# A change to a kernel

A Trainium2 kernel in raw Bass. Each change is traced through the code before it is run; then its result is given, and at the end why.

## The inputs

From the reference program:

~~~python
D_MODEL = 2048
BATCH = 1
SEQ = 512
DEPTH = 2
DEC_BATCH = 8
DEC_SEQ = 1
PAST_LEN = 2048
PAGE_SIZE = 128
N_EVEN = (DEPTH + 1) // 2
N_ODD = DEPTH // 2
BRANCH = D_MODEL // 2
HA = 4
DVA = BRANCH // HA
DKA = DVA // 2
GLA_RANK = 16
GLA_TAU = 16.0
GLA_CHUNK = 64
HB = 4
DVB = BRANCH // HB
DKB = DVB // 2
RET_CHUNK = 128
ROPE_BASE = 10000.0
HC = 8
DC = BRANCH // HC
SB_BLOCK = 128
SB_OFFSET_NEAR = 4.0
SB_OFFSET_FAR = 10.0
DG = 8
DGC = BRANCH // DG
D_CHUNK = 128
RMS_EPS = 1e-6
EVEN_SIZES = (HA * DKA, HA * DKA, HA * DVA, GLA_RANK, HA * DVA, HB * DKB, HB * DKB, HB * DVB, HB * DVB)
ODD_SIZES = (HC * DC, HC * DC, HC * DC, HC * DC, BRANCH, BRANCH, BRANCH)
W_EVEN = HA * DVA + HB * DVB
W_ODD = HC * DC + BRANCH
kernel_name = 'hybrid_gla_retnet_stickbreak_chunkmlp_step'
~~~

The reference program's inputs, by name, type and shape:

~~~text
x_prompt: float32 [1, 512, 2048]
x_sample: float32 [8, 1, 2048]
state_gla: float32 [1, 8, 4, 128, 256]
state_ret: float32 [1, 8, 4, 128, 256]
cache_k: float32 [1, 160, 128, 8, 128]
cache_v: float32 [1, 160, 128, 8, 128]
page_table: int32 [8, 16]
c_prompt: float32 [1, 2048]
c_sample: float32 [8, 2048]
e_norm_g: float32 [1, 2048]
e_w_ada: float32 [1, 2048, 6144]
e_b_ada: float32 [1, 6144]
e_w_in: float32 [1, 2048, 6160]
e_w_a2: float32 [1, 16, 512]
e_b_a: float32 [1, 512]
e_gla_norm_g: float32 [1, 1024]
e_ret_norm_g: float32 [1, 1024]
e_w_out: float32 [1, 2048, 2048]
o_norm_g: float32 [1, 2048]
o_w_ada: float32 [1, 2048, 6144]
o_b_ada: float32 [1, 6144]
o_w_in: float32 [1, 2048, 7168]
o_q_norm_g: float32 [1, 128]
o_k_norm_g: float32 [1, 128]
o_sb_offset: float32 [1, 8]
o_v_norm_g: float32 [1, 1024]
o_w_s: float32 [1, 8, 128, 128]
o_b_s: float32 [1, 8, 128]
o_w_out: float32 [1, 2048, 2048]
~~~

## The kernel

This version passes the check below. Parts that the changes do not touch are left out, as marked.

~~~python
from contextlib import ExitStack
import numpy as np
import concourse.bass as bass
from concourse import mybir
F32 = mybir.dt.float32
F32R = mybir.dt.float32r
I32 = mybir.dt.int32
ALU = mybir.AluOpType
ACT = mybir.ActivationFunctionType
P = 128
D = 2048
KC = D // P
T = 512
NB = 8
N = T + NB
HALF = N // 2
# ... lines 17 to 22 left out
HC = 8
# ... lines 24 to 34 left out
T_RA, T_L0, T_OUT0, T_L1A, T_L1B, T_OUT1 = 0, 1, 49, 65, 81, 121
TILE, MOD = "tile", "mod"
# ... lines 37 to 39 left out
L1A_ORDER = [TILE] * 4
# ... lines 41 to 43 left out
SLOTS = {"ada0": [u % 5 for u in range(64)], "ra": [4, 0], "l0": ([1, 2, 3, 4, 0] * 2 + RING) * 2, "out0": RING,
         "l1a": RING * 2, "l1b": [1, 2, 3, 4, 0] * 2, "out1": RING}
ADA = [(16, 0), (0, 0), (16, 1), (0, 1), (16, 2), (0, 2), (16, 3), (0, 3)]
OUT_FIRST = [(0, 0), (1, 0), (0, 1), (1, 1)]
L0_TO, L1A_TO, L1B_TO = [0, 1, 3, 2, 4, 5], [0, 1, 2, 3], [0, 1, 3, 4, 2]
OUT1_FIRST = [(0, 1), (0, 0), (1, 0), (1, 1)]
# ... lines 50 to 56 stand in the diff
    c = {}
    c["ident"] = np.eye(P)
    t = np.arange(P)
    same = (t[:, None] // CH) == (t[None, :] // CH)
    mid = (t // CH) * CH + CH // 2 - 1
    upto = (same & (t[:, None] <= t[None, :])).astype(np.float64)
# ... lines 63 to 66 left out
        m, last = to_mid[:, n * CH], upto[:, n * CH + CH - 1]
# ... lines 68 to 74 left out
    pick = np.zeros((P, HC))
# ... lines 76 to 81 left out
    pos = np.concatenate([np.arange(T), np.full(NB, NPAGE * PAGE)]).astype(np.float32)
# ... lines 83 to 89 left out
    m, last = CH // 2, CH
# ... lines 91 to 98 left out
def build(nc, a, o, cst):
    ctx = ExitStack()
    with ctx:
        def sb(name, shape, dt=F32):
            return ctx.enter_context(nc.sbuf_tensor(name, shape, dt))
        sems = {}
        def s(name):
            if name not in sems:
                sems[name] = ctx.enter_context(nc.semaphore(name))
            return sems[name]
        xt_dram = nc.dram_tensor("xt_scratch", [P, KC, N], F32).ap()
        x1_dram = nc.dram_tensor("x1_scratch", [P, KC, N], F32).ap()
        q_dram = nc.dram_tensor("q_scratch", [NB, BR], F32).ap()
        v_dram = nc.dram_tensor("v_scratch", [NB, 256], F32).ap()
        act_hi = sb("act_hi", [P, KC, N], F32R)
        act_lo = sb("act_lo", [P, KC, N], F32R)
        wide = sb("wide", [P, KC, N])
# ... lines 116 to 123 left out
        per_head = sb("per_head", [P, 3, HC])
        cond = sb("cond", [P, KC, 9])
        arena = sb("arena", [P, 16600])
# ... lines 127 to 133 left out
        G = [region(N) for _ in range(6)]
        t0_at = used[0]
        tmp = [region(N) for _ in range(5)]
# ... lines 137 to 145 left out
        S = region(2 * 256).rearrange("p (n d) -> p n d", n=2)
# ... lines 147 to 149 left out
        srow0 = tmp[3][0:NB, 0:256]
        rows = arena[:, t0_at:t0_at + 6 * 256].rearrange("p (t d) -> p t d", t=6)
        q32, rs = region(32), region(6)
        def values(i, b):
            if not (isinstance(i, int) and i == 2 * HEADS - 1):
                return wide[:, 12:16, :].rearrange("p c n -> p (c n)")[:, 256 * b:256 * b + 256]
            if b < 4:
                return wide[:, 14:16, :].rearrange("p c n -> p (c n)")[:, 256 * b:256 * b + 256]
# ... lines 158 to 160 left out
        hs = G[5][:, 0:KC * NB].rearrange("p (c n) -> p c n", n=NB)
# ... lines 162 to 186 left out
        OS = region(64).rearrange("p (h b) -> p h b", h=HC)
        GS = region(64).rearrange("p (h b) -> p h b", h=HC)
        zs = [region(128), mod[0].rearrange("p c n -> p (c n)")[:, 248:376]]
        zsa = region(128)
        qcol, qrow = za[:, 0:64], za[0:64, 64:64 + P]
# ... lines 192 to 195 left out
        ptab = sb("ptab", [1, NB * NPAGE], I32)
        yrow = arena[0:NB, base:base + D]
        yo = [arena[:, base + D + 512 * n:base + D + 512 * n + 512] for n in range(2)]
        pt = [ctx.enter_context(nc.psum_tensor(f"pt{n}", [P, 2, 512], F32)) for n in range(2)]
# ... lines 200 to 204 left out
        for name, iters, order in (("ada0", 1, ADA_ORDER), ("ra", 1, [TILE]), ("l0", 8, L0_ORDER),
                                   ("out0", 8, OUT_ORDER), ("l1a", 4, L1A_ORDER), ("l1b", 8, L1B_ORDER),
                                   ("out1", 8, OUT_ORDER)):
            kinds = [k for k in order for _ in range(2)]
            loads = [k for k in (L0_LOADS if name == "l0" else order) for _ in range(2)]
# ... lines 210 to 235 left out
        def tile_no(name, i, u):
            return number(name, i, u, TILE)
# ... lines 238 to 274 left out
        def _(sp):
# ... lines 276 to 279 left out
            def load(name, i, u, src, turns):
                sl, _ = unit(name, i, u)
# ... lines 282 to 289 left out
            def load_tile(name, i, u, hh, w, col, turns=None):
                load(name, i, u, w[:, 8 * hh:8 * hh + 8, bass.ds(col, P)], turns)
            def load_mod(name, i, u, n, w, col, turns=None):
                load(name, i, u, w[:, 2 * n:2 * n + 2, bass.ds(col, 512)], turns)
            def weights(name, i, order, w_tile, tile_cols, mods=(), turns=None):
                seen = {TILE: 0, MOD: 0}
                for u in phases[name][3]:
                    kind = order[u // 2]
                    n = seen[kind]
                    seen[kind] += 1
                    if kind is TILE:
                        load_tile(name, i, u, n % 2, w_tile, tile_cols[n // 2], turns)
                    else:
                        w_mod, col = mods[n // 8]
                        load_mod(name, i, u, n % 8, w_mod, col, turns)
            v = {k: a[k][0].rearrange("(c p) n -> p c n", p=P)
                 for k in ("e_w_ada", "o_w_ada", "e_w_in", "o_w_in", "e_w_out", "o_w_out")}
# ... lines 307 to 331 left out
            for hh in range(2):
                load_tile("ra", 0, hh, hh, v["e_w_in"], E_RA)
# ... lines 334 to 340 left out
            def mods(i, gate0):
                b = (v["e_w_ada"], i * 512 + 2 * D) if gate0 else (v["o_w_ada"], i * 512 + (2 * D - 512 * HEADS))
                return (v["o_w_ada"], i * 512), b
            weights("l0", 0, L0_ORDER, v["e_w_in"], gla_cols(0), mods(0, True))
            with sp.Fori(1, HEADS) as i:
                weights("l0", i, L0_ORDER, v["e_w_in"], gla_cols(i), mods(i, True), (1, HEADS))
            with sp.Fori(HEADS, 2 * HEADS) as i:
                weights("l0", i, L0_ORDER, v["e_w_in"], ret_cols(i), mods(i, False), (HEADS, 2 * HEADS))
            for u, (t, hh) in enumerate(OUT_FIRST):
                load("out0", 0, u, v["e_w_out"][:, 8 * hh:8 * hh + 8, P * t:P * t + P], None)
            with sp.Fori(1, 8) as j:
# ... lines 352 to 358 stand in the diff
                col = (O_K, O_V, O_GD, O_U, O_G)[u // 2]
                load_tile("l1b", i, u, u % 2, v["o_w_in"], i * P + col, (1, 8))
            def out1_load(u):
                t, hh = OUT1_FIRST[u]
                load("out1", 0, u, v["o_w_out"][:, 8 * hh:8 * hh + 8, P * t:P * t + P], None)
# ... lines 364 to 396 left out
        def split_ahead(order, ahead):
            us = [u for u in range(2 * len(order)) if order[u // 2] is TILE]
            after = us + [2 * len(order) + x for x in ahead]
            return {u: after[k + 2] for k, u in enumerate(us) if k + 2 < len(after)}
        def goes_on(name, order, u):
            return order[u // 2] is TILE or (name == "l0" and u in (7, 21))
        def go_on(mix):
            if mix is not None:
                next(mix, None)
        def finish(mix):
            for _ in mix:
                pass
        FINE = (22, 23, 26, 27)
        def last_passed(rest, first, own):
            yield
            for n in range(8):
                if n != 2:
                    go_on(rest)
                yield
            for n in range(6):
                go_on(first)
                yield
            for n in range(3):
                go_on(own)
                yield
            yield
        def passed(rest, first):
            yield
            for n in range(8):
                if n != 2:
                    go_on(rest)
                yield
            for n in range(6):
                go_on(first)
                yield
        @block.tensor
        def _(pe):
# ... lines 434 to 438 left out
            def unit_ready(name, i, u):
                n = tile_no(name, i, u)
                pe.wait_ge(s("split_hi"), n + 1)
                pe.wait_ge(s("split_lo"), n + 1)
                return tile_no(name, i if isinstance(i, int) else 0, u) % 2
            def tile_unit(name, i, u, hh, par, stage, mix=None, turn_=None, part=(0, 8), half=None):
                b = unit_ready(name, i, u)
                turn_ = hh if turn_ is None else turn_
                for k in range(*part):
                    c, at = 8 * hh + k, 8 * turn_ + k
                    if stage is not None:
                        pe.wait_ge(s("act_ready"), 16 * stage + at + 1)
                    hi, lo = w_hi[:, b, P * k:P * k + P], w_lo[:, b, P * k:P * k + P]
                    for w, x in ((hi, act_hi), (hi, act_lo), (lo, act_hi)):
                        for h in range(2):
                            last = mm(pt[par][:, h, 0:HALF], w, x[:, c, HALF * h:HALF * h + HALF],
                                      start=(at == 0 and w is hi and x is act_hi), stop=(at == 15 and w is lo))
                    if k % 2 and k < 7:
                        go_on(mix)
                    if k == 3:
                        go_on(half)
                if part[1] == 8:
                    last.then_inc(s("pe_tile"), 1)
                go_on(mix)
# ... lines 463 to 468 left out
                    last = mm(bank[q:q + 9, :], cond[:, c, :], raw[:, sl, 512 * k:512 * k + 512],
                              start=(c < 4), stop=(c >= 12))
                last.then_inc(s("pe_mod"), 1)
            def mod_fold(g, bank):
                pe.wait_ge(s("mod_row"), g + 1)
# ... lines 474 to 484 stand in the diff
                            pe.wait_ge(s("evac"), tile0 + t - 1 + (late0 if t == 0 else 0))
                        tile_unit(name, i, u, hh, (par0 + t) % 2, stage if t == 0 else None,
                                  half=mix if u in fine else None)
                        t += hh
                    else:
                        if m % 8 == 0:
                            pe.wait_ge(s("mod_read"), group + m // 8)
                        mod_unit(name, i, u, 2 * (m % 8), M[3])
                        m += 1
                    if fold is not None:
                        mod_fold(fold, M[3])
                        fold = None
                    if kind is MOD and m % 8 == 0:
                        fold = group + (m // 8 - 1)
                    if goes_on(name, order, u):
                        go_on(mix)
# ... lines 501 to 508 left out
            def x_chunk(c):
# ... lines 510 to 515 left out
                for t in range(NT):
                    tr(pt[b][:, 0, P * t:P * t + P], xin[:, t, P * c:P * c + P])
                tr(pt[b][:, 1, 0:8], xin[0:NB, 4, P * c:P * c + P]).then_inc(s("xt"), 1)
# ... lines 519 to 540 left out
            walk("ra", 0, [TILE], 1, 0, stage=0)
# ... lines 542 to 555 left out
            def first0(i, gla):
                pe.wait_ge(s("evac"), i * 6 + (T_L0 + 2))
# ... lines 558 to 566 left out
                tr(M[0][0:NB, 0:P], G[0][:, T:N])
                tr(M[0][0:NB, P:2 * P], G[1][:, T:N]).then_inc(s("v_t"), 1)
                yield
                pe.wait_ge(s("evac"), i * 6 + (T_L0 + 4))
# ... lines 571 to 637 left out
            def l0(i, mix, fine=()):
                walk("l0", i, L0_ORDER, i * 6 + T_L0, 1, group=i * 2 + 8, mix=mix, fine=fine)
# ... lines 640 to 648 left out
            for u, part in ((0, (0, 4)), (0, (4, 8)), (1, (0, 4)), (1, (4, 8)),
                            (2, (0, 6)), (3, (0, 6)), (2, (6, 8)), (3, (6, 8))):
                t, hh = OUT_FIRST[u]
                if hh == 0 and part[0] == 0:
                    pe.wait_ge(s("evac"), T_OUT0 + t - 1)
                tile_unit("out0", 0, u, hh, (T_OUT0 + t) % 2, 1 if t == 0 else None, part=part)
                if u == 0:
                    go_on(rest)
                if u == 1 and part[0] == 0:
                    finish(rest)
            with pe.Fori(1, 8) as j:
                walk("out0", j, OUT_ORDER, j * 2 + T_OUT0, T_OUT0 % 2)
            pe.wait_ge(s("x_sq"), 2)
            feature_sum(tmp[4], M[0], M[1][:, 0:8], "x_ss")
            def l1a_mix():
                for n in range(L1A_STEPS):
                    for r in range(4):
                        if n == Q_SUM[r]:
                            pe.wait_ge(s("q_sq"), r + 1)
                            for t in range(2):
                                mm(M[t], ones[:, :], tmp[t][:, 0:T])
# ... lines 670 to 681 stand in the diff
                for e in range(2):
                    last = mm(M[3][:, 384 + 4 * e:388 + 4 * e], orow[:, P * e:P * e + P],
                              cm["pick"][:, 4 * e:4 * e + 4])
                last.then_inc(s("picked"), 1)
            def value_pages(i, k):
                if k == 0:
                    pe.wait_ge(s("s_weight"), i + 1)
                for p in (2 * k, 2 * k + 1):
                    slot = value_slot(p)
                    pe.wait_ge(s(f"page{slot}"), value_loads(i, p) * 16)
                    for q in range(4):
                        last = mm(M[3][32 * q:32 * q + NB, 0:256], wv[:, 8 * p:8 * p + 8],
                                  pages[:, slot, 256 * q:256 * q + 256], start=(p == 0), stop=(p == NPAGE - 1))
                    last.then_inc(s("v_free"), 1)
            def mix1(i):
# ... lines 697 to 706 left out
                if first:
                    pe.wait_ge(s("vd_sq"), 4)
# ... lines 709 to 721 left out
                tr(M[2][0:NB, P:2 * P], tmp[2][:, T:N]).then_inc(s("p0"), 1)
                value_pages(i, 1)
                yield
                pe.wait_ge(s("evac"), i * 5 + (T_L1B + 2))
# ... lines 726 to 737 left out
                tr(M[2][0:NB, 256:256 + P], G[0][:, T:N])
                tr(M[2][0:NB, 384:384 + P], G[1][:, T:N]).then_inc(s("z"), 1)
# ... lines 740 to 766 left out
            def l1b(i, odd):
                mix = mix1(i)
                walk("l1b", i, L1B_ORDER, i * 5 + T_L1B, (T_L1B + odd) % 2, mix=mix)
# ... lines 770 to 775 left out
            def transposed(j, t):
                pe.wait_ge(s("evac"), j * 2 + (T_OUT1 + t + 1))
# ... lines 778 to 783 left out
                tr(M[2 + t][0:NB, 0:P], y[:, T:N]).then_inc(s("y1_t"), 1)
# ... lines 785 to 793 left out
            go_on(mix)
            for u, (t, hh) in enumerate(OUT1_FIRST):
                if u % 2 == 0:
                    pe.wait_ge(s("evac"), T_OUT1 + t - 1)
                tile_unit("out1", 0, u, hh, (1 + t) % 2, 3 if t == 0 else None, last_pick() if u == 0 else None, u % 2)
                go_on(mix)
            walk("out1", 1, OUT_ORDER, T_OUT1 + 2, 1, mix=turn(1, False))
            with pe.Fori(2, 8) as j:
                walk("out1", j, OUT_ORDER, j * 2 + T_OUT1, 1, mix=turn(j, False))
            transposed(7, 1)
        @block.scalar
        def _(act):
            step = Chain(act, "act_step")
            def f(out, x, fn, **kw):
                return act.activation(out, x, fn, **kw)
            def hi(name, i, u):
                sl, loaded = unit(name, i, u)
                n = tile_no(name, i, u)
                act.wait_ge(s(f"raw{sl}"), loaded)
# ... lines 813 to 822 stand in the diff
                        hi(name, i, split[u])
                    if evac is not None and u % 2:
                        act.wait_ge(s("pe_tile"), tile_no(name, i, u) + 1)
                        evac(u // 2, pt[(par0 + u // 2) % 2][:, :, 0:HALF]).then_inc(s("evac"), 1)
                    if goes_on(name, order, u):
                        go_on(mix)
# ... lines 829 to 839 left out
            def norm(k, part):
                act.wait_ge(s("ns"), 4 * k + part + 1)
                cs = slice(4 * part, 4 * part + 4)
                f(act_hi[:, cs, T:N], hs[:, cs, :], ACT.Copy).then_inc(s("ns_hi"), 1)
                for c in range(4 * part, 4 * part + 4):
# ... lines 845 to 847 left out
            def take(c):
                f(act_hi[:, c, :], wide[:, c, :], ACT.Copy).then_inc(s("act_hi"), 1)
# ... lines 850 to 854 left out
            act.dma_start(xin[0:NB, 4, :], a["x_sample"].rearrange("b o d -> (b o) d")).then_inc(s("x_in"), 16)
# ... lines 856 to 858 left out
            for c in range(KC):
                act.wait_ge(s("xt"), c + 1)
                f(wide[:, c, 0:T], pt[c % 2][:, 0, :], ACT.Copy).then_inc(s("xt_a"), 1)
            act.wait_ge(s("xt_a"), KC)
            act.wait_ge(s("xt_s"), KC)
            for c in range(KC):
                if c >= 2:
                    act.wait_ge(s("x_acc"), c - 1)
                f(tmp[2 + c % 2], wide[:, c, :], ACT.Square).then_inc(s("x_sqc"), 1)
            step.straight()
            norm_rstd(0)
            for part in range(3):
                norm(0, part)
            hi("ra", 0, 0)
            hi("ra", 0, 1)
            norm(0, 3)
            walk("ra", 0, [TILE], ahead=(2, 3))
# ... lines 876 to 890 left out
            def first0(i, gla):
                if gla:
                    f(lah, la[:, :, bass.ds(i * P, P)], ACT.Copy).then_inc(s("lah"), 1)
                act.wait_ge(s("v_t"), i + 1)
                f(vtok[:, 0:2, :], M[1].rearrange("p (t d) -> p t d", t=2), ACT.Copy)
                f(vtok[:, 2:4, :], M[2].rearrange("p (t d) -> p t d", t=2), ACT.Copy).then_inc(s("vtok"), 1)
                yield
                if gla:
# ... lines 899 to 902 left out
                    f(small[:, 24:32], sdec[:, bass.ds(i * NB, NB)], ACT.Copy).then_inc(s("decay"), 1)
# ... lines 904 to 907 left out
                f(ktok, M[0].rearrange("p (t d) -> p t d", t=NT), ACT.Copy).then_inc(s("ktok"), 1)
                yield
                yield
            def rest0(i):
                yield
                act.wait_ge(s("os"), i + 1)
                f(rows[:, 4:6, :], M[2].rearrange("p (t d) -> p t d", t=2), ACT.Copy).then_inc(s("o_a"), 1)
                act.wait_ge(s("o"), i + 1)
                for d in range(2):
                    last = f(rows[:, 2 * d:2 * d + 2, :], M[d].rearrange("p (t d) -> p t d", t=2), ACT.Copy)
# ... lines 918 to 928 left out
            def l0(i, mix, ahead=(2, 3), fine=()):
                walk("l0", i, L0_ORDER, mix, ahead=ahead, fine=fine)
# ... lines 931 to 945 left out
            act.wait_ge(s("pe_tile"), tile_no("out0", 0, 0))
            for c in range(4):
                take(c)
            go_on(rest)
            for c in range(4, 8):
                take(c)
            go_on(rest)
            take(8)
            take(9)
            hi("out0", 0, 2)
            for c in range(10, 14):
                take(c)
            hi("out0", 0, 3)
# ... lines 959 to 962 left out
            hi("out0", 0, 4)
            hi("out0", 0, 5)
            for t in range(2):
                act.wait_ge(s("evac"), T_OUT0 + t + 1)
                f(tmp[2 + t], wide[:, t, :], ACT.Square).then_inc(s("y_sq"), 1)
            def y_squares(j):
                yield
                yield
                for t in range(2):
                    act.wait_ge(s("evac"), j * 2 + (T_OUT0 + t + 1))
                    act.wait_ge(s("y_acc"), j * 2 + t - 1)
                    f(tmp[2 + t], wide[:, bass.ds(j * 2 + t, 1), :].rearrange("p c n -> p (c n)"), ACT.Square)\
# ... lines 975 to 977 left out
            def out0(j):
                mix = y_squares(j)
                walk("out0", j, OUT_ORDER, mix)
                finish(mix)
            with act.Fori(1, 8) as j:
                out0(j)
# ... lines 984 to 990 stand in the diff
                if k == 0:
                    act.wait_ge(s("evac"), T_L1A + 8 + 2 * r + 2)
                    f(pair_b, pair(r), ACT.Square).then_inc(s("vd_x2"), 1)
                if k == 1:
                    act.wait_ge(s("vd_u"), r + 1)
# ... lines 996 to 1001 stand in the diff
                    for r in range(4):
                        if n == Q_AT[r]:
                            act.wait_ge(s("evac"), T_L1A + 2 * r + 2)
                            f(pair_a, pair(r), ACT.Square).then_inc(s("q_sq"), 1)
                        if n == Q_SUM[r]:
                            act.wait_ge(s("q_ss"), r + 1)
                            for t in range(2):
                                f(tmp[t][:, 0:T], M[t], ACT.Ln, scale=1.0 / DH, bias=eps[:, 0:1])
                                last = f(tmp[t][:, T:N], M[2][:, 8 * t:8 * t + 8], ACT.Ln, scale=1.0 / DH,
                                         bias=eps[:, 0:1])
                            step(last)
                            f(pair_a, pair_a, ACT.Exp, scale=-0.5).then_inc(s("q_rs"), 1)
                        value_gate(r, n - V_AT[r])
                    if n == Q_SUM[3] + 2:
                        act.wait_ge(s("q_t"), 1)
                        f(qrow, M[1][0:64, 0:P], ACT.Copy).then_inc(s("q_row"), 1)
                        act.wait_ge(s("q_row"), 1)
# ... lines 1019 to 1026 stand in the diff
                first = isinstance(i, int) and i == 0
                act.wait_ge(s("zs_abs"), i + 1)
                step(f(zsa, zsa, ACT.Exp, scale=-1.0))
                f(zsa, zsa, ACT.Ln, bias=1.0).then_inc(s("zs_l"), 1)
                if first:
                    value_gate(3, 1)
# ... lines 1033 to 1047 left out
                act.wait_ge(s("evac"), i * 5 + (T_L1B + 1))
# ... lines 1049 to 1056 left out
                f(ktok1, M[0].rearrange("p (t d) -> p t d", t=NT), ACT.Copy)
                f(vtok1, M[1].rearrange("p (t d) -> p t d", t=NT), ACT.Copy).then_inc(s("tok_a"), 1)
# ... lines 1059 to 1065 left out
                for n, (src, big, small_) in enumerate(((ktok1, a["k_prompt_out"], a["k_sample_out"]),
# ... lines 1067 to 1069 left out
                    act.dma_start(small_[0, :, 0, bass.ds(i, 1), :].rearrange("b h d -> b (h d)"),
                                  srow[0:NB, P * n:P * n + P]).then_inc(s("kv_out"), 16)
                act.dma_start(a["chunk_v_out"][0, :, 0, bass.ds(i * P, P)],
                              srow[0:NB, 2 * P:3 * P]).then_inc(s("cv_out"), 16)
                yield
                act.wait_ge(s("evac"), i * 5 + (T_L1B + 4))
# ... lines 1076 to 1084 left out
            def l1b(i, odd):
                mix = mix1(i, odd)
                walk("l1b", i, L1B_ORDER, mix,
                     evac=lambda k, x: f(G[L1B_TO[k]].rearrange("p (a n) -> p a n", a=2), x, ACT.Copy),
                     par0=(T_L1B + odd) % 2)
                finish(mix)
            act.wait_ge(s("evac"), T_L1B)
# ... lines 1092 to 1094 left out
            act.wait_ge(s("g1_clamp"), HC)
            sigmoid(pair_c).then_inc(s("g1_sig"), 1)
            act.wait_ge(s("pe_tile"), tile_no("out1", 0, 0))
            for c in TAKE1:
                if c == TAKE1[0]:
                    act.wait_ge(s("gated"), HC - 1)
                if c == KC - 1:
                    act.wait_ge(s("gated"), HC)
# ... lines 1103 to 1105 left out
            act.wait_ge(s("kv_out"), 64 * HC)
            step.straight()
            def rows_out(j, first):
                def rows(j, t):
# ... lines 1110 to 1112 left out
                    f(yo[t], M[t], ACT.Copy).then_inc(s("yo"), 1)
# ... lines 1114 to 1120 left out
            walk("out1", 0, OUT_ORDER, rows_out(0, True))
            walk("out1", 1, OUT_ORDER, rows_out(1, False))
            with act.Fori(2, 7) as j:
                walk("out1", j, OUT_ORDER, rows_out(j, False))
            walk("out1", 7, OUT_ORDER, rows_out(7, False), ahead=())
            act.wait_ge(s("y1_t"), 16)
            act.wait_ge(s("y_out1"), 7 * 16)
            f(yo[1], M[1], ACT.Copy).then_inc(s("yo"), 1)
        @block.vector
        def _(dve):
            step = Chain(dve, "dve_step")
            tt, ts_, stt, copy = dve.tensor_tensor, dve.tensor_scalar, dve.scalar_tensor_tensor, dve.tensor_copy
            def lo(name, i, u):
                sl = unit(name, i, u)[0]
                n = tile_no(name, i, u)
                dve.wait_ge(s("split_hi"), n + 1)
                if not (isinstance(n, int) and n < 2):
                    dve.wait_ge(s("pe_tile"), n - 1)
                b = tile_no(name, i if isinstance(i, int) else 0, u) % 2
                tt(w_lo[:, b, :], raw[:, sl, :], w_hi[:, b, :].bitcast(F32), ALU.subtract)\
                    .then_inc(s("split_lo"), 1)
            def halves(x):
                return x.rearrange("p (a n) -> p a n", a=2)
            def mod_rows(name, i, u, bank):
                dve.wait_ge(s("pe_mod"), mod_no(name, i, u) + 1)
                copy(mrow[:, :], bank[:, :]).then_inc(s("mod_row"), 1)
            def mod_add(group, layer, col, bank):
                dve.wait_ge(s("mod_col"), group + 1)
# ... lines 1149 to 1164 stand in the diff
                        if u == at:
                            read_out(k, last)
                    if u in split and name != "l1b":
                        lo(name, i, split[u])
                    if order[u // 2] is TILE and u % 2 == 1:
                        if t not in late and evac is not None:
                            read_out(t, u)
                        t += 1
                    if u in split and name == "l1b":
                        lo(name, i, split[u])
                    if fold is not None:
                        mod_add(group + fold, *mods[fold], M[3])
                        fold = None
                    if order[u // 2] is MOD:
                        m += 1
                        if m % 8 == 0:
                            mod_rows(name, i, u, M[3])
                            fold = m // 8 - 1
                    if goes_on(name, order, u):
                        go_on(mix)
            def norm(k, part):
                dve.wait_ge(s("mod_read"), 24 if k else 2 * part + 2)
                cs, ss = slice(4 * part, 4 * part + 4), slice(16 + 4 * part, 20 + 4 * part)
                g = cols[:, C_NORM[k] + 4 * part:C_NORM[k] + 4 * part + 4].unsqueeze(2).to_broadcast([P, 4, 9])
# ... lines 1189 to 1191 left out
                step(tt(h4, wide[:, cs, T:N], tmp[4][:, T:N].unsqueeze(1).to_broadcast([P, 4, NB]), ALU.mult))
                step(tt(h4, h4, mod[k][:, ss, 1:9], ALU.mult))
                tt(h4, h4, mod[k][:, cs, 1:9], ALU.add).then_inc(s("ns"), 1)
                def scaled(c):
                    if c >= 4:
                        dve.wait_ge(s("act_ready"), 32 * k + c - 3)
                    stt(tmp[c % 4][:, 0:T], wide[:, c, 0:T], mod[k][:, 16 + c, 0:1], tmp[4][:, 0:T],
                        ALU.mult, ALU.mult).then_inc(s("n_t"), 1)
                scaled(4 * part)
                dve.wait_ge(s("ns"), 4 * k + part + 1)
                dve.wait_ge(s("ns_hi"), 4 * k + part + 1)
                tt(act_lo[:, cs, T:N], h4, act_hi[:, cs, T:N].bitcast(F32), ALU.subtract)
                for c in range(4 * part, 4 * part + 4):
                    if c + 1 < 4 * part + 4:
# ... lines 1206 to 1208 left out
                    stt(act_lo[:, c, 0:T], tmp[c % 4][:, 0:T], mod[k][:, c, 0:1],
                        act_hi[:, c, 0:T].bitcast(F32), ALU.add, ALU.subtract).then_inc(s("act_ready"), 1)
            def take(stage, c, at=None):
                dve.wait_ge(s("act_hi"), 16 * stage + (c if at is None else at) + 1)
                tt(act_lo[:, c, :], wide[:, c, :], act_hi[:, c, :].bitcast(F32), ALU.subtract)\
                    .then_inc(s("act_ready"), 1)
# ... lines 1215 to 1220 left out
            step(copy(csm, M[1][:, 0:144]))
# ... lines 1222 to 1226 left out
            copy(cols[:, :], M[0][:, 0:154]).then_inc(s("cols"), 1)
# ... lines 1228 to 1233 left out
            for c in range(KC):
                dve.wait_ge(s("xt"), c + 1)
                copy(wide[:, c, T:N], pt[c % 2][:, 1, 0:8]).then_inc(s("xt_s"), 1)
            ada0(2)
            for c in range(KC):
                dve.wait_ge(s("x_sqc"), c + 1)
                if c == 0:
                    copy(tmp[4], tmp[2]).then_inc(s("x_acc"), 1)
# ... lines 1242 to 1252 left out
            lo("ra", 0, 0)
            lo("ra", 0, 1)
# ... lines 1255 to 1257 left out
            walk("ra", 0, [TILE], lambda k, x: copy(halves(ra_rows[0:RANK, :]), x[0:RANK]), ahead=(2, 3))
            dve.wait_ge(s("evac"), 1)
            dve.engine_nop().then_inc(s("ra"), 1)
            def decay_gates():
                yield
                dve.wait_ge(s("la_x"), 1)
                for t in range(3):
                    last = copy(la[:, t, :], M[t])
# ... lines 1266 to 1268 left out
                copy(la[:, 3, :], M[0])
                copy(sdec, M[1][:, 0:32]).then_inc(s("la_copied"), 1)
# ... lines 1271 to 1281 left out
            def evac0(i, mixing):
                def evac(k, x):
                    to = L0_TO[k]
                    if mixing:
                        if to < 2:
                            dve.wait_ge(s("v_t"), i)
                        elif to == 3:
                            dve.wait_ge(s("sc"), i)
                        elif to == 2:
                            dve.wait_ge(s("o"), i)
                        else:
                            dve.wait_ge(s("mixed"), i * 2)
                    d = halves(G[to])
                    return ts_(d, x, SCALE, None, ALU.mult) if to == 2 else copy(d, x)
                return evac
            def first0(i, gla):
                dve.wait_ge(s("v_t"), i + 1)
                copy(srow0, M[0][0:NB, 0:256]).then_inc(s("srow0"), 1)
                yield
                yield
                dve.wait_ge(s("evac"), i * 6 + (T_L0 + 4))
# ... lines 1303 to 1316 left out
                copy(q32[:, 0:NB], G[2][:, T:N])
# ... lines 1318 to 1321 left out
                step(tt(st, st, small[:, 24:32].unsqueeze(2).to_broadcast([P, NB, 256]), ALU.mult))
# ... lines 1323 to 1329 left out
                for b in range(NB):
# ... lines 1331 to 1351 left out
            def rest0(i):
# ... lines 1353 to 1365 left out
                dve.wait_ge(s("evac"), i * 6 + (T_L0 + 6))
# ... lines 1367 to 1375 left out
                for d in range(2):
                    to = wide[:, bass.ds(i * 2 + d, 1), :].rearrange("p c n -> p (c n)")
# ... lines 1378 to 1383 left out
            def l0(i, mix, mixing, gate0, ahead=(2, 3), fine=()):
                b = (0, i * 4 + 32) if gate0 else (1, i * 4 + (32 - 4 * HEADS))
                walk("l0", i, L0_ORDER, evac0(i, mixing), 1, group=i * 2 + 8, mods=((1, i * 4), b), mix=mix,
                     ahead=ahead, fine=fine)
# ... lines 1388 to 1406 left out
            def residual(l, x, j, t, y):
                yt = tmp[t]
                step(copy(halves(yt), x))
# ... lines 1410 to 1414 left out
            def add_squares(j, t, first=False, last=False):
                dve.wait_ge(s("y_sq"), j * 2 + (t + 1))
                if first:
                    copy(tmp[4], tmp[2 + t]).then_inc(s("y_acc"), 1)
# ... lines 1419 to 1429 left out
            def evac_out0(j):
                def evac(k, x):
                    dve.wait_ge(s("evac"), j * 2 + (T_OUT0 + k))
                    return residual(0, x, j, k, wide[:, bass.ds(j * 2 + k, 1), :].rearrange("p c n -> p (c n)"))
                return evac
            def out0(j):
                mix = sums(j, False)
                walk("out0", j, OUT_ORDER, evac_out0(j), T_OUT0 % 2, mix=mix)
                finish(mix)
            def evac_first(t, u):
                dve.wait_ge(s("pe_tile"), tile_no("out0", 0, u) + 1)
                evac_out0(0)(t, pt[(T_OUT0 + t) % 2][:, :, 0:HALF]).then_inc(s("evac"), 1)
            for c in range(4):
                take(1, c)
            go_on(rest)
            for c in range(4, 10):
                take(1, c)
            lo("out0", 0, 2)
            for c in range(10, 14):
                take(1, c)
            lo("out0", 0, 3)
# ... lines 1451 to 1453 left out
            dve.wait_ge(s("act_ready"), 32)
            evac_first(0, 2)
            lo("out0", 0, 4)
            evac_first(1, 3)
            lo("out0", 0, 5)
            add_squares(0, 0, True)
            step.straight()
            with dve.Fori(1, 8) as j:
                step.body(j, 1, 4)
                out0(j)
            step.end(7, 4)
# ... lines 1465 to 1470 stand in the diff
            step.straight()
            def gelu_arg(y, x):
                step(ts_(y, y, 0.044715, 1.0, ALU.mult, ALU.add))
                step(stt(y, y, GELU, x, ALU.mult, ALU.mult))
                return ts_(y, y, -40.0, None, ALU.max)
            def key_page(b, p, to):
# ... lines 1477 to 1480 left out
                for h in range(HC):
# ... lines 1482 to 1488 left out
            def pair(r):
                return g23 if r % 2 else g01
            def value_gate(r, k):
                g = pair(r)
                if k == 0:
                    dve.wait_ge(s("vd_x2"), r + 1)
                    gelu_arg(pair_b, g).then_inc(s("vd_u"), 1)
# ... lines 1496 to 1503 stand in the diff
                    tt(tmp[4], tmp[4], tmp[3], ALU.add).then_inc(s("vd_sq"), 1)
                    dve.wait_ge(s("vd_sq"), r + 1)
            def l1a_mix():
                for n in range(L1A_STEPS):
                    for r in range(4):
                        if n == Q_SUM[r] + 1:
                            dve.wait_ge(s("q_rs"), r + 1)
# ... lines 1511 to 1527 stand in the diff
                for off in (0, 512, 896, 1024):
                    last = tt(x[:, off:off + P], x[:, off:off + P], cm["below"][:, :], ALU.mult)
                return last
            def rows_kept(n):
                dve.wait_ge(s("v_free"), n * 16)
                copy(orow, M[3][:, 0:256]).then_inc(s("orow"), 1)
            def rows_picked(n):
                dve.wait_ge(s("picked"), n)
                copy(OS[:, :, bass.ds(n - 1, 1)].rearrange("p (q e) b -> p e (q b)", e=2),
                     M[3][:, 384:384 + HC].rearrange("p (e q) -> p e q", e=2)).then_inc(s("mixed1"), 1)
            def gate(n):
# ... lines 1539 to 1545 left out
                to = wide[:, bass.ds(hd + 8, 1), :].rearrange("p c n -> p (c n)")
                copy(GS[:, bass.ds(hd, 1), :].rearrange("p c n -> p (c n)"), G[2][:, T:N])
# ... lines 1548 to 1550 left out
                tt(wide[:, bass.ds(hd, 1), 0:T].rearrange("p c n -> p (c n)"), G[2][:, 0:T], M[0], ALU.mult)\
                    .then_inc(s("gated"), 1)
            def mix1(i, odd, last=False):
# ... lines 1554 to 1558 left out
                def v_normed():
                    stt(tmp[2], wide[:, bass.ds(i + 8, 1), :].rearrange("p c n -> p (c n)"),
                        cols[:, bass.ds(i + C_VN, 1)], G[5], ALU.mult, ALU.mult).then_inc(s("vn"), 1)
                zv = zi.rearrange("p (g h) -> p g h", h=HC)
                dve.wait_ge(s("k_free"), i * 16 + 16)
                step(stt(zv, zv, SCALE, per_head[:, 0:1, :].to_broadcast([P, NPAGE, HC]), ALU.mult, ALU.add))
# ... lines 1565 to 1576 left out
                step(copy(later[:, 112:120], zsa[:, 120:128]))
# ... lines 1578 to 1589 left out
                copy(tmp[1], wide[:, bass.ds(i, 1), :].rearrange("p c n -> p (c n)"))
# ... lines 1591 to 1603 left out
                copy(srow[0:NB, 2 * P:3 * P], M[2][0:NB, P:2 * P])
# ... lines 1605 to 1609 left out
                copy(vntok, M[2].rearrange("p (t d) -> p t d", t=NT)).then_inc(s("tok_v"), 1)
# ... lines 1611 to 1616 left out
                copy(srow[0:NB, 0:2 * P], M[2][0:NB, 256:512]).then_inc(s("srow"), 1)
# ... lines 1618 to 1635 left out
                dve.wait_ge(s("evac"), i * 5 + (T_L1B + 5))
# ... lines 1637 to 1640 left out
            def l1b(i, odd, last=False):
                mix = mix1(i, odd, last)
                walk("l1b", i, L1B_ORDER, None, mix=mix)
# ... lines 1644 to 1648 left out
            dve.wait_ge(s("pe_tile"), tile_no("out1", 0, 0))
            for n, c in enumerate(TAKE1):
                if n == 4:
                    gate(HC)
                if c == 0:
                    rows_picked(8)
                    dve.wait_ge(s("mixed1"), HC)
                    tt(wide[:, 0:HC, T:N], OS, GS, ALU.mult).then_inc(s("mixed1_all"), 1)
                take(3, c, n)
            step.straight()
            def row(j, t):
                dve.wait_ge(s("y1_t"), j * 2 + (t + 1))
                copy(yrow[:, bass.ds(j * 256 + P * t, P)], M[2 + t][0:NB, 0:P]).then_inc(s("ys"), 1)
# ... lines 1662 to 1669 left out
            def out1(j, first=False, ahead=(0, 1)):
                def evac(k, x):
                    dve.wait_ge(s("evac"), j * 2 + (T_OUT1 + k))
                    if not first:
                        dve.wait_ge(s("y1_t"), j * 2 + (k - 1))
                    return residual(1, x, j, k, G[2 + k])
                mix = rows_out(j, first)
                walk("out1", j, OUT_ORDER, evac, 1, mix=mix, ahead=ahead)
            dve.wait_ge(s("act_ready"), 64)
# ... lines 1679 to 1684 left out
            out1(7, ahead=())
            row(7, 1)
        def layer1_pages(pool):
# ... lines 1688 to 1719 left out
            with pool.Fori(2, NB) as b:
# ... lines 1721 to 1723 left out
        def _(pool):
# ... lines 1725 to 1782 left out
            with pool.Fori(0, 8) as j:
                for t in range(2):
                    pool.wait_ge(s("evac"), j * 2 + (T_OUT0 + t - 1))
# ... lines 1786 to 1788 left out
            pool.wait_ge(s("evac"), T_OUT0 + 16)
            pool.dma_start(x1_dram, wide[:, :, :]).then_inc(s("x1_out"), 16)
            pool.wait_ge(s("x1_out"), 16)
            layer1_pages(pool)
            def fetch_x(j, t):
                pool.wait_ge(s("evac"), j * 2 + (T_OUT1 + t - 1))
# ... lines 1795 to 1803 left out
            pool.wait_ge(s("act_ready"), 64)
# ... lines 1805 to 1848 left out
~~~

## The check

Each version is built for the chip and then run in the instruction-level simulator with its race detector on. The run must end, and the outputs must be finite and agree with the reference within bounds. A version can fail by a data race, a semaphore race, a deadlock, NaN or inf, wrong values, a read of memory that it has not written, or a refusal by the build. The simulator fills memory that was never written with NaN and refuses most reads of bytes that still belong to an earlier tile.

## Change 1, to the kernel above

~~~diff
--- before.py
+++ after.py
@@ -50,7 +50,7 @@
 TAKE1 = [8, 9, 10, 11, 12, 13, 14, 15, 0, 1, 2, 3, 4, 5, 6, 7]
 Q_AT, Q_SUM, V_AT = [4, 8, 13, 17], [5, 10, 14, 19], [22, 26, 31, 35]
 L1A_STEPS = 36
-KEYS0_AT = [23, 24, 25, 26, 27, 28, 29, 30, 31, 32, 33, 33, 34, 34, 35, 35]
+KEYS0_AT = [23, 24, 24, 25, 25, 28, 28, 29, 30, 30, 31, 33, 33, 34, 34, 35]
 KEYS_AT = [1, 3, 4, 5, 7, 8, 9, 10]
 C_BADA, C_NORM, C_MIX, C_VN, C_QN, C_KN = (0, 48), (96, 112), 128, 144, 152, 153
 def constants():
@@ -352,7 +352,10 @@
                 weights("out0", j, OUT_ORDER, v["e_w_out"], [j * 256, j * 256 + P], turns=(1, 8))
             def l1a_cols(j):
                 return [(O_Q if j < 2 else O_VD) + (j % 2) * 512 + P * t for t in range(4)]
-            for j in range(4):
+            for u in range(8):
+                t, hh = OUT_FIRST[u] if u < 4 else (u // 2, u % 2)
+                load_tile("l1a", 0, u, hh, v["o_w_in"], l1a_cols(0)[t])
+            for j in range(1, 4):
                 weights("l1a", j, L1A_ORDER, v["o_w_in"], l1a_cols(j))
             cv = a["cache_v"][0].rearrange("n s h d -> n s (h d)")
             def l1b_load(i, u):
@@ -474,11 +477,12 @@
                 for j in range(4):
                     last = mm(bank[:, 9 * j:9 * j + 9], mrow[:, P * j:P * j + P], cm["fold9"][:, :])
                 last.then_inc(s("mod_col"), 1)
-            def walk(name, i, order, tile0=None, par0=None, stage=None, group=None, late0=0, mix=None, fine=()):
-                go_on(mix)
-                t = m = 0
+            def walk(name, i, order, tile0=None, par0=None, stage=None, group=None, late0=0, mix=None, fine=(), begin=0):
+                if not begin:
+                    go_on(mix)
+                t, m = begin // 2, 0
                 fold = None
-                for u in range(2 * len(order)):
+                for u in range(begin, 2 * len(order)):
                     kind, hh = order[u // 2], u % 2
                     if kind is TILE:
                         if hh == 0:
@@ -670,12 +674,20 @@
                                 last = mm(M[2][:, 8 * t:8 * t + 8], ones[:, :], tmp[t][:, T:N])
                             last.then_inc(s("q_ss"), 1)
                     if n == Q_SUM[3] + 2:
-                        pe.wait_ge(s("q_col"), 1)
+                        pe.wait_ge(s("q_n"), 5)
                         tr(M[1][0:64, 0:P], qcol).then_inc(s("q_t"), 1)
                     yield
             mix = l1a_mix()
+            go_on(mix)
+            for u, part in ((0, (0, 8)), (1, (0, 8)), (2, (0, 6)), (3, (0, 6)), (2, (6, 8)), (3, (6, 8))):
+                t, hh = OUT_FIRST[u]
+                if hh == 0:
+                    pe.wait_ge(s("evac"), T_L1A + t - 1)
+                tile_unit("l1a", 0, u, hh, (T_L1A + t) % 2, 2 if t == 0 else None, part=part)
+            for _ in range(4):
+                go_on(mix)
             for j in range(4):
-                walk("l1a", j, L1A_ORDER, j * 4 + T_L1A, T_L1A % 2, stage=2 if j == 0 else None, mix=mix)
+                walk("l1a", j, L1A_ORDER, j * 4 + T_L1A, T_L1A % 2, mix=mix, begin=0 if j else 4)
             finish(mix)
             def pick(n):
                 pe.wait_ge(s("orow"), n)
@@ -813,10 +825,11 @@
                 if not (isinstance(n, int) and n < 2):
                     act.wait_ge(s("pe_tile"), n - 1)
                 f(w_hi[:, tile_no(name, i if isinstance(i, int) else 0, u) % 2, :], raw[:, sl, :], ACT.Copy).then_inc(s("split_hi"), 1)
-            def walk(name, i, order, mix=None, ahead=(0, 1), fine=(), evac=None, par0=0):
-                go_on(mix)
+            def walk(name, i, order, mix=None, ahead=(0, 1), fine=(), evac=None, par0=0, begin=0):
+                if not begin:
+                    go_on(mix)
                 split = split_ahead(order, ahead)
-                for u in range(2 * len(order)):
+                for u in range(begin, 2 * len(order)):
                     if u in fine:
                         go_on(mix)
                     if u in split:
@@ -984,7 +997,20 @@
             norm_rstd(1)
             for part in range(4):
                 norm(1, part)
+                if part in (1, 2):
+                    hi("l1a", 0, part + 1)
             step.straight()
+            def evac_l1a(j):
+                def evac(k, x):
+                    n = 4 * j + k
+                    if 4 <= n < 12:
+                        act.wait_ge(s("q_n"), (n - 4) // 2 + 1)
+                    return f(G[L1A_TO[k]].rearrange("p (a n) -> p a n", a=2), x, ACT.Copy)
+                return evac
+            for t in range(2):
+                hi("l1a", 0, 4 + t)
+                act.wait_ge(s("pe_tile"), tile_no("l1a", 0, 2 + t) + 1)
+                evac_l1a(0)(t, pt[(T_L1A + t) % 2][:, :, 0:HALF]).then_inc(s("evac"), 1)
             def pair(r):
                 return g23 if r % 2 else g01
             def value_gate(r, k):
@@ -996,6 +1022,7 @@
                     sigmoid(pair_b).then_inc(s("vd_sig"), 1)
                 if k == 2:
                     act.wait_ge(s("vd_g"), r + 1)
+                    f(wide[:, 2 * r + 8:2 * r + 10, :].rearrange("p c n -> p (c n)"), pair(r), ACT.Copy)
                     f(pair_b, pair(r), ACT.Square).then_inc(s("vd_g2"), 1)
             def l1a_mix():
                 for n in range(L1A_STEPS):
@@ -1019,8 +1046,10 @@
                         act.dma_start(q_dram.rearrange("b (h p) -> (b h) p", p=P), qrow).then_inc(s("q_out"), 16)
                     yield
             mix = l1a_mix()
+            for _ in range(5):
+                go_on(mix)
             for j in range(4):
-                walk("l1a", j, L1A_ORDER, mix)
+                walk("l1a", j, L1A_ORDER, mix, evac=evac_l1a(j), par0=T_L1A % 2, begin=0 if j else 4)
             finish(mix)
             step.straight()
             def mix1(i, odd):
@@ -1149,16 +1178,18 @@
                 tt(mod[layer][:, bass.ds(col, 4), :], bank[:, 0:36].rearrange("p (j n) -> p j n", j=4),
                    cols[:, bass.ds(col + C_BADA[layer], 4)].unsqueeze(2).to_broadcast([P, 4, 9]),
                    ALU.add).then_inc(s("mod_read"), 1)
-            def walk(name, i, order, evac=None, par0=0, group=None, mods=(), mix=None, ahead=(0, 1), late=None, fine=()):
+            def walk(name, i, order, evac=None, par0=0, group=None, mods=(), mix=None, ahead=(0, 1), late=None, fine=(),
+                     begin=0):
                 late = late or {}
-                go_on(mix)
-                t = m = 0
+                if not begin:
+                    go_on(mix)
+                t, m = begin // 2, 0
                 fold = None
                 def read_out(k, u):
                     dve.wait_ge(s("pe_tile"), tile_no(name, i, u) + 1)
                     evac(k, pt[(par0 + k) % 2][:, :, 0:HALF]).then_inc(s("evac"), 1)
                 split = split_ahead(order, ahead)
-                for u in range(2 * len(order)):
+                for u in range(begin, 2 * len(order)):
                     if u in fine:
                         go_on(mix)
                     for k, (at, last) in late.items():
@@ -1465,6 +1496,10 @@
             add_squares(7, 1, last=True)
             for part in range(4):
                 norm(1, part)
+                if part in (1, 2):
+                    lo("l1a", 0, part + 1)
+            for t in range(2):
+                lo("l1a", 0, 4 + t)
             dve.wait_ge(s("act_ready"), 48)
             dve.wait_ge(s("x1_out"), 16)
             step(dve.memset(tmp[4], 0.0))
@@ -1496,8 +1531,6 @@
                 if k == 1:
                     dve.wait_ge(s("vd_sig"), r + 1)
                     tt(g, g, pair_b, ALU.mult).then_inc(s("vd_g"), 1)
-                    dve.wait_ge(s("vd_g"), r + 1)
-                    step(copy(wide[:, 2 * r + 8:2 * r + 10, :].rearrange("p c n -> p (c n)"), g))
                 if k == 3:
                     dve.wait_ge(s("vd_g2"), r + 1)
                     step(tt(tmp[4], tmp[4], tmp[2], ALU.add))
@@ -1511,17 +1544,20 @@
                             for t in range(2):
                                 last = stt(wide[:, 2 * r + t, :], G[r % 2 * 2 + t], cols[:, C_QN:C_QN + 1], tmp[t],
                                            ALU.mult, ALU.mult)
-                            step(last)
+                            last.then_inc(s("q_n"), 1)
+                            dve.wait_ge(s("q_n"), r + 1)
                         value_gate(r, n - V_AT[r])
                     if n == Q_SUM[3] + 1:
-                        copy(qcol.rearrange("p (b h) -> p h b", b=NB), wide[:, 0:HC, T:N]).then_inc(s("q_col"), 1)
+                        copy(qcol.rearrange("p (b h) -> p h b", b=NB), wide[:, 0:HC, T:N]).then_inc(s("q_n"), 1)
                     for p in range(NPAGE):
                         if n == KEYS0_AT[p]:
                             key_page(0, p, zs[0])
                     yield
             mix = l1a_mix()
+            for _ in range(5):
+                go_on(mix)
             for j in range(4):
-                walk("l1a", j, L1A_ORDER, lambda k, x: copy(halves(G[L1A_TO[k]]), x), T_L1A % 2, mix=mix)
+                walk("l1a", j, L1A_ORDER, mix=mix, begin=0 if j else 4)
             finish(mix)
             step.straight()
             def masks(x):
~~~

### Trace

1. Hunks in order.
- H1: KEYS0_AT moves the DVE `key_page(0, p, zs[0])` calls earlier; page 2 goes from step 25 to 24.
- H2: SP loads l1a turn 0, units 0–3, in OUT_FIRST order.
- H3: the PE `walk` gains `begin`.
- H4: PE waits `q_n>=5` instead of `q_col`, runs units 0–3 by parts on pt[1] and pt[0], then walks from unit 4.
- H5: the ACT `walk` gains `begin`.
- H6: ACT issues `hi` for units 2 and 3 inside `norm(1)`; new `evac_l1a` writes G[0..3] from pt, waits `q_n`, increments `evac`.
- H7: ACT `value_gate` k==2 copies `pair(r)` into `wide[:, 2r+8:2r+10]`.
- H8: ACT advances its mix 5 times and walks with evac.
- H9: the DVE `walk` gains `begin`.
- H10: DVE issues `lo` for units 2–5 early.
- H11: the DVE wait on `vd_g` and the `step(copy(wide...))` are removed.
- H12: DVE increments and waits `q_n`, `q_col` becomes `q_n`, and the DVE walk loses its evac.

2. Load order against use. OUT_FIRST gives u0=(0,0), u1=(1,0), u2=(0,1), u3=(1,1) on both SP and PE; u4–7 are (2,0), (2,1), (3,0), (3,1). T_L1A=65, so tile 0 uses pt[1] and tile 1 uses pt[0]. `start` fires at `at == 0` (u0, u1) and `stop` at `at == 15`, in part (6,8). Each half h has its own 512-column bank. Both sides agree.

3. Can the early splits deadlock? Take n0 as the tile number of unit 0. `hi(2)` waits `pe_tile>=n0+1`, the end of u0, which needs `act_ready` up to 32+8=40, chunks 0–7, made in parts 0 and 1. It stands after part 1. `hi(3)` waits for u1, which has stage None and needs `evac>=65`. Splits of units 0 and 1 come from `ahead=(0, 1)` of the last out0 turn. u2 part (0,6) needs chunks 8–13, from parts 2 and 3, both issued before `hi(4)`. `pe_tile` increments come in the order u0, u1, u2(6,8), u3(6,8). `hi(4)` waits n0+3, evac of tile 0 waits n0+3, `hi(5)` and evac of tile 1 wait n0+4. u2 uses w buffer 0 and u3 buffer 1, and neither is overwritten before its increment. No cycle forms.

4. Walk resumed at u=4: t=2, wait `evac>=65+2-1=66`, met by the evac of tile 0 (65→66). Parity (1+2)%2=1 is the bank that evac read. `split` maps 4→6, 5→7, 6→8, 7→9, so no unit is split twice or skipped. PSUM reads by ACT into fp32 SBUF are legal.

5. Mix alignment. Earlier, turn 0 advanced 1+8=9 steps. Now it advances 5+4=9 on all three engines. In turn j≥1, step 9j runs at the start and step 9j+1+u after unit u. In turn 0, step u+1 runs after unit u≥4. ACT step 4 waits `evac>=67`, which its own two evacs supply. PE step 5 follows u4 and waits `q_sq>=1`, which depends only on tiles 0 and 1. The steps line up.

6. `q_n` counts. DVE increments at steps 6, 11, 15 and 20 (values 1–4), and the `qcol` copy at step 20 makes 5, after `wait_ge(q_n, 4)`. PE waits for 5 at step 21. All increments come from DVE. ACT waits: tiles 4,5→1; 6,7→2; 8,9→3; 10,11→4. Tile 4 is evacuated before ACT step 11, tile 6 before step 15 (needs DVE step 11), tile 8 before step 20 (needs DVE 15), tile 10 before step 24 (needs DVE 20). DVE step 11 needs `q_rs>=2` from ACT step 10, which is earlier. DVE step 20 needs ACT step 19, earlier than 24. These waits order the G overwrites after the q readers.

7. Tiles 12–15 have no `q_n` wait. Do they overwrite g01 and g23 under a reader? Tile 12 is evacuated before ACT step 29. The last DVE access to pair(0) is the `tt(g, g, pair_b)` at step 23, and ACT waited `vd_g>=1` at step 24. For pair(1): DVE write at step 27, ACT wait at step 28, tile 14 evacuated before step 33. DVE is ordered. The remaining readers are ACT's own copy and Square at step 24; the Square increments `vd_g2`. DVE waits on it at step 25. PE's later `pe_tile` waits on `split_lo` from DVE `lo` after step 25, and ACT's evac waits on that `pe_tile`. The chain covers the Square.

8. The new ACT copy into `wide[8+2r..]` carries no increment. Its source is complete through `vd_g`. It is followed by the Square with `vd_g2`. The Trainium skill's page "PSUM — Partial Sum Buffer" states that the ScalarE queue is strict FIFO, so the copy precedes that increment. The reader `v_normed` on DVE comes after DVE's k==3 waits for r=0..2. For r=3, V_AT=35 allows only k=0 in l1a; k=1 to 3 run in `mix1` under `first`, and those lines are mostly left out.

9. Earlier readers of `wide[8:16]`. DVE `norm(1)` reads it before later `lo` increments that reach ACT through `vd_g`. The Pool DMA to `x1_dram` reads all of `wide`; DVE waits `x1_out>=16` before its mix, and `vd_g` comes from DVE after that wait. The ACT write is therefore behind the DMA.

10. Removed wait `vd_g>=r+1` on DVE. It ordered DVE's `tt` against its own next instructions. That `tt` reads `pair_b`, next written by ACT's Square after `vd_g`. Later DVE work on g or `pair_b` (k==3) waits `vd_g2`, which follows `vd_g`. The wait is replaced by that chain. The `step` removed here and the one at `step(last)` sit in straight code, not inside a counted `step.body`.

11. First ACT evacs write G[0], G[1] before DVE reaches `act_ready>=48` and `x1_out`. They wait `pe_tile>=n0+3`, which needs `act_ready>=48`, so all of `norm(1)` precedes them. `hs` lives in G[5], untouched. `x1_out` guards `wide`, which DVE still writes only after that wait. The lines of `residual` and of the Pool out0 loop that might use G are left out.

12. `pair_a` at ACT step 4 is written after ACT's norm and evacs, behind `act_ready>=48`, so DVE's `tmp[c % 4]` reads are finished. The rewrite at step 8 waits `evac>=69`; DVE's step 6 reads tmp[0], tmp[1]. Earlier, DVE itself evacuated tile 3 after step 6, which gave the order. Now ACT evacuates: tile 3 waits `pe_tile` of u7, which needs `split_lo` of unit 7, issued at DVE u=5, after step 5 and before step 6. So ACT step 8 follows DVE step 5 only. ACT u=6 issues `hi(8)` and u=7 `hi(9)`, waiting on `raw` and `pe_tile` of u6 and u7, which give no more. No `q_n>=1` wait appears until tile 4.

13. Test of that gap. `q_sq` feeds `mm(M[t], ones, tmp[t][:, 0:T])`, and ACT writes `tmp[t]` by Ln then runs Exp on `pair_a`, so `pair_a` is tmp[0:2]. DVE step 6 reads `tmp[t]` after `q_rs>=1`. ACT step 8 writes `pair_a` with Square of pair(1). Nothing printed orders them. Check r=2: ACT step 13 follows evac of tile 5; `pe_tile` of u3 in turn 1 needs `lo` of unit 3, issued at DVE u=1, after step 10 and before step 11, and the `q_n` wait there is only 1. The DVE reads at step 11 are unordered with step 13 as well. Step 17 against step 15 needs `q_n>=3` and has 2: the same gap.

14. H1: the `key_page` body and the Pool page loads are left out; page 0 stays at step 23, after `q_t` at step 21.

15. Weighing. Counts and flow close without deadlock or semaphore ambiguity. The unordered pair is ACT's `f(pair_a, pair(r), ACT.Square)` at steps 8, 13 and 17 against DVE's `stt(..., tmp[t])` at steps 6, 11 and 15, a write after read on tmp[0:2] whose order came from the DVE evac that moved away. The race detector should report it first at step 8, ahead of any wrong values.

Verdict before the run: it fails with a data race (chance of passing: 6 in 100).

### Result

The version failed with a data race.

~~~text
RaceCondition: Single-core race (core 0)
WRITE(arena) without proper synchronization with prior op READ(arena) which is DVE instruction #901, but this WRITE is only synchronized with DVE instructions through #900.
Prior Instruction I-18000 : DVE TensorScalarPtr wait:S[q_rs]>=1 out=[dt.float32@wide_set:[[8320, 128], [1, 520]]] in=[dt.float32@arena_set+512:[[16600, 128], [1, 520]], dt.float32@cols_set+152:[[154, 128], [1, 1]], dt.float32@arena_set+3632:[[16600, 128], [1, 520]]] op0=AluOpType.mult reverse0=False op1=AluOpType.mult reverse1=False apply_transpose=False is_tensor_scalar_addr=False is_scalar_tensor_tensor=True is_tensor_tensor_scan=False negate_second_output=False 
Current Instruction I-15109 : ACT Activation wait:S[evac]>=69 out=[dt.float32@arena_set+3632:[[16600, 128], [1, 1040]]] in=[dt.float32@arena_set+1552:[[16600, 128], [1, 1040]], 0, 1, 0] func=ActivationFunctionType.Square  update:S[q_sq]++1
~~~

## Trying a fix

Steps 12 and 13 found it: DVE #901 is the `stt` reading `tmp[t]`, and ACT's `pair_a` Square behind `evac>=69` sees only #900. Before each Square, ACT needs `q_n>=r`. The `vd_x2` Square likewise overwrites `pair_b` under DVE's `k == 3` reads and needs `vd_sq>=r`.

~~~diff
--- before.py
+++ after.py
@@ -1017,4 +1017,6 @@
                 if k == 0:
                     act.wait_ge(s("evac"), T_L1A + 8 + 2 * r + 2)
+                    if r:
+                        act.wait_ge(s("vd_sq"), r)
                     f(pair_b, pair(r), ACT.Square).then_inc(s("vd_x2"), 1)
                 if k == 1:
@@ -1030,4 +1032,6 @@
                         if n == Q_AT[r]:
                             act.wait_ge(s("evac"), T_L1A + 2 * r + 2)
+                            if r:
+                                act.wait_ge(s("q_n"), r)
                             f(pair_a, pair(r), ACT.Square).then_inc(s("q_sq"), 1)
                         if n == Q_SUM[r]:
~~~

ACT steps 8, 13 and 17 now follow DVE steps 6, 11 and 15; ACT steps 26, 31 and 35 follow DVE steps 25, 29 and 34. Each awaited DVE step needs only earlier ACT signals, so no cycle appears in printed code, and the next increment of either semaphore needs a later ACT signal. The remaining risk is the moved `key_page` calls and the left-out users of `G` and `tmp`, which the first race may have hidden. Chance of passing: 80 in 100.

The patched version passed the check.

The run confirms that the patched version builds, ends and shows no race; it was not run on a chip. The `q_n` waits cure the reported race; they hold a Square, and what follows it in ACT's stream, until the previous round's scaling is done. The `vd_sq` waits were not tested alone, and that `pair_b` is `tmp[2]` and `tmp[3]` is inferred, since its definition is left out. By the printed code, the first `q_n` wait could also stand before tile 3's evacuation in `evac_l1a` (not run).

## Why change 1 failed

The rule is in the Trainium skill's "Trainium Architecture — The Big Picture": the engines run independently and only semaphores order them. A count protects a buffer only if the increment comes after the last reader. Before the change, DVE evacuated the second tile of each q pair after the previous round's `stt` pair in its own stream, so its `evac` increment covered those reads.

The same holds for `pair_b`: DVE's later evacuations stood behind the previous round's `k == 3` adds.

A chip is exposed too: if DVE lags, it would scale q by squares instead of the norm factor (not run).

The trace in hindsight. Steps 12 and 13 decided it, and both hold. Step 15 is incomplete: the trace missed a second gap of the same kind, ACT's `f(pair_b, pair(r), ACT.Square)` at steps 26, 31 and 35 against DVE's reads of `tmp[2]` and `tmp[3]` at steps 25, 29 and 34, which the patched version closes with `vd_sq>=r`. No run reported that gap, nor the later `pair_a` gaps that step 13 named. Steps 8, 11 and 14 rested on left-out lines; the patched version passed with those parts of the change in place.

To carry over. When an instruction and its semaphore increment move to another engine, list every wait on that semaphore. For each one, check whether it also ordered the old engine's earlier reads or writes of a buffer that is used after the wait.
